# A change to a kernel

A Trainium2 kernel in raw Bass. Each change is traced through the code before it is run; then its result is given, and at the end why.

## The inputs

From the reference program:

~~~python
D_MODEL = 1024
BATCH = 1
SEQ = 128
DEPTH = 2
DEC_BATCH = 1
DEC_SEQ = 1024
PAST_LEN = 128
GRID_W = 64
N_MIXERS = 2
N_HYENA = (DEPTH + 1) // 2
N_SSD = DEPTH // 2
RMS_EPS = 1e-6
HY_SHORT_W = 3
HY_EMB = 33
HY_BANDS = (HY_EMB - 1) // 2
HY_HIDDEN = 64
HY_SHORT_DECAY_FRAC = 0.3
HY_LONG_DECAY_FRAC = 1.5
HY_DECAY_TARGET = 1e-2
HY_MAX_DECAY = math.log(HY_DECAY_TARGET) / HY_SHORT_DECAY_FRAC
HY_MIN_DECAY = math.log(HY_DECAY_TARGET) / HY_LONG_DECAY_FRAC
SSD_D_INNER = 2 * D_MODEL
SSD_HEAD_DIM = 64
SSD_HEADS = SSD_D_INNER // SSD_HEAD_DIM
SSD_GROUPS = 4
SSD_STATE = 128
SSD_CONV_W = 5
SSD_CHUNK = 128
SSD_XBC = SSD_D_INNER + 2 * SSD_GROUPS * SSD_STATE
SSD_IN = SSD_D_INNER + SSD_XBC + 2 * SSD_HEADS
N_EXPERTS = 16
EXPERT_FF = 1024
EC_FACTOR = 2
kernel_name = 'hybrid_hyena_ssd_expert_choice_dit_step'
~~~

The reference program's inputs, by name, type and shape:

~~~text
x_prompt: float32 [1, 128, 1024]
x_sample: float32 [1, 1024, 1024]
state_ssd: float32 [1, 1, 2, 32, 64, 128]
c: float32 [1, 1024]
c_ctx: float32 [1024]
norm_g: float32 [2, 2, 1024]
ada_w: float32 [2, 1024, 6144]
ada_b: float32 [2, 6144]
hy_in_w: float32 [1, 1024, 3072]
hy_in_b: float32 [1, 3072]
hy_short_w: float32 [1, 3, 3072]
hy_short_b: float32 [1, 3072]
hy_f_w1: float32 [1, 33, 64]
hy_f_b1: float32 [1, 64]
hy_f_w2: float32 [1, 64, 64]
hy_f_b2: float32 [1, 64]
hy_f_w3: float32 [1, 64, 2048]
hy_f_freq: float32 [1, 64]
hy_f_bias: float32 [1, 1024]
hy_out_w: float32 [1, 1024, 1024]
ssd_in_w: float32 [1, 1024, 5184]
ssd_conv_w: float32 [1, 5, 3072]
ssd_conv_b: float32 [1, 3072]
ssd_dt_bias: float32 [1, 2, 32]
ssd_A_log: float32 [1, 2, 32]
ssd_D: float32 [1, 32]
ssd_norm_g: float32 [1, 2048]
ssd_out_w: float32 [1, 2048, 1024]
moe_router: float32 [2, 1024, 16]
moe_w_gate: float32 [2, 16, 1024, 1024]
moe_w_up: float32 [2, 16, 1024, 1024]
moe_w_down: float32 [2, 16, 1024, 1024]
final_norm_g: float32 [1024]
~~~

## The kernel

This version passes the check below. Parts that the changes do not touch are left out, as marked.

~~~python
from contextlib import ExitStack
import numpy as np
import concourse.bass as bass
from concourse import mybir
F32 = mybir.dt.float32
F32R = mybir.dt.float32r
U32 = mybir.dt.uint32
ALU = mybir.AluOpType
ACT = mybir.ActivationFunctionType
AX = mybir.AxisListType
P = 128
D = 1024
KD = D // P
TILES = 9
CTX_ROWS = 128
LAT = 1024
TOK = CTX_ROWS + LAT
CTX, LATENT = 0, 1
EPS = 1e-6
HALF = 512
# ... lines 21 to 23 left out
HEADS = 32
# ... lines 25 to 28 left out
Z_TILES = 16
EXPERTS = 16
CAP_LAT = 2 * LAT // EXPERTS
CAP_CTX = 2 * CTX_ROWS // EXPERTS
# ... lines 33 to 36 left out
V_G1, V_A2, V_B2, V_G2 = range(4)
# ... lines 38 to 46 left out
class Chain:
    def __init__(self, eng, sem, base=0):
        self.eng, self.sem, self.base, self.n = eng, sem, base, 0
    def step(self, ins):
        ins.then_inc(self.sem, 1)
        self.n += 1
        return self.base + self.n
    def link(self, ins):
        self.eng.wait_ge(self.sem, self.step(ins))
# ... lines 56 to 62 left out
    def sb(self, name, shape, dt=F32):
        return self.ctx.enter_context(self.nc.sbuf_tensor(self.prefix + name, shape, dt))
# ... lines 65 to 70 left out
def phase_modulation(nc, io, keep):
# ... lines 72 to 74 left out
    with ExitStack() as ctx:
# ... lines 76 to 80 left out
        rows = m.sb("rows", [2, 6 * D])
# ... lines 82 to 86 left out
        pb = m.psum()
# ... lines 88 to 91 left out
        s_ct = m.sem("cond_transposed")
# ... lines 93 to 101 left out
        with nc.Block() as block:
            @block.sync
            def _(sp):
# ... lines 105 to 109 left out
                with sp.Fori(1, COLUMNS // RING) as i:
                    for r in range(RING):
                        sp.wait_ge(s_acc, i * RING + (r - RING + 1))
                        sp.dma_start(w[:, r, :, :], ada[:, 0, :, bass.ds((i * RING + r) * HALF, HALF)]).then_inc(s_w[r], 16)
# ... lines 114 to 117 left out
            def _(act):
# ... lines 119 to 125 left out
                act.wait_ge(s_ct, 1)
# ... lines 127 to 131 left out
            def _(pe):
                pe.wait_ge(keep["s_const"], 16)
                pe.wait_ge(s_c, 32)
                pe.transpose(pb[:, 0, 0:16], cond_rows[:, :], keep["ident"][0:16, 0:16]).then_inc(s_ct, 1)
# ... lines 136 to 148 left out
                for n, cnt in enumerate(keep["param_counts"]):
                    pe.transpose(pb[:, 4 + n // 4, (n % 4) * P:(n % 4) * P + cnt], stage[0:cnt, n, :],
                                 keep["ident"][0:cnt, 0:cnt]).then_inc(s_tr, 1)
                pe.wait_ge(s_back, 32)
                for c in range(2):
                    pe.transpose(pb[:, 6, c * P:c * P + 48], mrows[:, c, :], keep["ident"][0:48, 0:48]).then_inc(s_tr, 1)
            @block.vector
            def _(dve):
                ch = Chain(dve, s_dve)
                ch.link(dve.memset(keep["eps"][:, :], EPS))
                dve.wait_ge(s_bias, 64)
                for layer in range(2):
                    filt.angles(dve, pb, layer)
                    with dve.Fori(layer * COLUMNS // RING // 2, (layer + 1) * COLUMNS // RING // 2) as i:
                        for r in range(RING):
                            dve.wait_ge(s_acc, i * RING + (r + 1))
                            at = bass.ds((i * RING + r) * HALF, HALF)
                            dve.tensor_tensor(rows[:, at], pb[0:2, 1 + r, :], bias[:, at], ALU.add).then_inc(s_row, 1)
                dve.wait_ge(s_row, COLUMNS)
                dve.scalar_tensor_tensor(a_row[:, :], rows[:, 4 * D:5 * D], 1.0, gain[:, :], ALU.add, ALU.mult).then_inc(s_arow, 1)
# ... lines 169 to 177 left out
def modulation_out(sp, io, layer, rows, a_row, mrows, s_out, s_back):
    for which, src in ((V_G1, 2), (V_B2, 3), (V_G2, 5)):
        sp.dma_start(io["vec_dram"][layer, :, which, :], rows[:, src * D:(src + 1) * D]).then_inc(s_out, 16)
    sp.dma_start(io["vec_dram"][layer, :, V_A2, :], a_row[:, :]).then_inc(s_out, 16)
    sp.dma_start(io["mod_dram"][layer], rows[:, :]).then_inc(s_out, 16)
# ... lines 183 to 186 left out
    at = layer * 48
# ... lines 188 to 193 left out
def phase_norm(nc, io, keep, layer):
    x_rows = io["x_dram"].rearrange("(t p) d -> t p d", p=P)
    with ExitStack() as ctx:
# ... lines 197 to 204 left out
        pb = m.psum()
# ... lines 206 to 226 left out
        with nc.Block() as block:
# ... lines 228 to 295 left out
            def _(dve):
# ... lines 297 to 318 left out
                def tile_rest(t):
                    dve.wait_ge(s_hi, t + 1)
                    dve.tensor_tensor(h_lo[:, :, t * P:(t + 1) * P], hf[:, t % 2, :, :],
                                      h_hi[:, :, t * P:(t + 1) * P].bitcast(F32), ALU.subtract).then_inc(s_lo, 1)
# ... lines 323 to 330 left out
def phase_hyena_in(nc, io, keep):
    win = io["hy_in_w"][0].rearrange("(k p) (s j c) -> p k s j c", p=P, s=3, c=P)
    PARTS = (1, 2, 0)
    with ExitStack() as ctx:
# ... lines 335 to 342 left out
        pb = m.psum()
# ... lines 344 to 361 left out
        with nc.Block() as block:
# ... lines 363 to 397 left out
            def _(act):
                def evict(b, n, i):
# ... lines 400 to 404 left out
                    col = 72 + part * 8
# ... lines 406 to 411 left out
                    act.activation(mid[:, pd, :], pad[:, pd, 1:1 + GAPPED], ACT.Identity,
                                   bias=prm[:, 2, bass.ds(i * 2 + (96 + part * 8 + b), 1)],
                                   scale=prm[:, 2, bass.ds(i * 2 + (24 + part * 8 + b), 1)]).then_inc(s_mid, 1)
# ... lines 415 to 446 left out
            def _(dve):
# ... lines 448 to 451 left out
                def rest(b, n, i):
                    q = 3 * b + n
                    dve.wait_ge(s_hi, i * 6 + (q + 1))
                    dve.tensor_tensor(split[:, q % 2, 1, :, :], w[:, b, :, PARTS[n], :],
                                      split[:, q % 2, 0, :, :].bitcast(F32), ALU.subtract).then_inc(s_lo, 1)
                rest(0, 0, 0)
                rest(0, 1, 0)
                def tiles(i, is_last):
                    ch = Chain(dve, s_dve, i * 6)
                    for b in range(2):
                        for n, part in enumerate(PARTS):
# ... lines 463 to 465 left out
                            first = prm[:, 2, bass.ds(i * 2 + (part * 8 + b), 1)]
# ... lines 467 to 488 left out
            def _(pool):
                with pool.Fori(0, 4) as i:
# ... lines 491 to 493 left out
                    for b in range(2):
                        pool.wait_ge(s_ur, i * 6 + 3 * (b + 1))
                        pool.dma_start(u_dram[:, :, bass.ds((i * 2 + b) * P, P)], u_rows[:, b, :, :]).then_inc(s_us[b], 16)
# ... lines 497 to 505 left out
class Filter:
# ... lines 507 to 509 left out
        self.io, self.filt = io, filt
# ... lines 511 to 513 left out
        self.col = m.sb("f_columns", [HY_HID, 5])
# ... lines 515 to 522 left out
    def load(self, eng):
        io, s_in = self.io, self.s_in
# ... lines 525 to 527 left out
        for n, name in enumerate(("hy_f_b1", "hy_f_b2", "hy_f_freq")):
            eng.dma_start(self.col[:, n:n + 1], io[name].rearrange("a h -> h a")).then_inc(s_in, 16)
# ... lines 530 to 534 left out
        for n, (at, width) in enumerate(self.pieces):
# ... lines 536 to 540 left out
    def angles(self, dve, pb, layer):
        ch = Chain(dve, self.s_dve, layer * (2 + len(self.pieces) + 4))
        arg, turns, col = self.arg, self.turns, self.col
# ... lines 544 to 549 left out
        for n, (at, width) in enumerate(self.pieces):
# ... lines 551 to 566 left out
def phase_long_conv(nc, io, keep):
    FW = 2 * 256 + 9 * 256
    with ExitStack() as ctx:
# ... lines 570 to 590 left out
        pb = m.psum()
# ... lines 592 to 613 left out
        DVE_STEPS = 19 + 9 + BLOCKS * 5 + 4 + CT_HALF * 15
        def fcol(group, part, half=0):
# ... lines 616 to 618 left out
        with nc.Block() as block:
            @block.sync
            def _(sp):
                def filter_half(h):
                    at = slice(h * HALF, (h + 1) * HALF)
                    sp.dma_start(delta[:, :], io["deltas"][:, at].partition_broadcast(P)).then_inc(s_half, 16)
# ... lines 625 to 734 left out
            def _(dve):
                tt_ = dve.tensor_tensor
                with dve.Fori(0, 2) as h:
                    ch = Chain(dve, s_dve, h * DVE_STEPS)
                    step = ch.step
                    def done():
                        dve.wait_ge(s_dve, ch.base + ch.n)
# ... lines 742 to 769 left out
                    tt_(zz(1), a, b, ALU.subtract).then_inc(s_zk, 1)
                    step(tt_(zz(2), zz(4), zz(6), ALU.subtract))
                    tt_(zz(3), zz(7), zz(5), ALU.subtract).then_inc(s_zk, 1)
# ... lines 773 to 791 left out
                    tt_(zz(1), a, b, ALU.subtract).then_inc(s_zu, 1)
                    step(tt_(zz(2), x(0), x(2), ALU.subtract))
                    tt_(zz(3), x(3), x(1), ALU.subtract).then_inc(s_zu, 1)
# ... lines 795 to 856 left out
def phase_hyena_out(nc, io, keep):
    x_rows = io["x_dram"].rearrange("(t p) d -> t p d", p=P)
    with ExitStack() as ctx:
# ... lines 860 to 867 left out
        pb = m.psum()
# ... lines 869 to 878 left out
        with nc.Block() as block:
            @block.sync
            def _(sp):
# ... lines 882 to 884 left out
                for c in range(2):
                    sp.dma_start(gate[:, c, :], io["vec_dram"][0, c, V_G1:V_G1 + 1, :].partition_broadcast(P)).then_inc(s_gate, 16)
# ... lines 887 to 895 left out
            def _(act):
# ... lines 897 to 906 left out
                for half in range(2):
                    cols = slice(half * HALF, (half + 1) * HALF)
                    act.wait_ge(s_w[half], 16)
                    act.activation(w_parts[:, 0, :, cols], w[:, :, cols], ACT.Copy).then_inc(s_hi, 1)
# ... lines 911 to 937 left out
            def _(dve):
                def rest_of_weights(half):
                    cols = slice(half * HALF, (half + 1) * HALF)
                    dve.wait_ge(s_hi, 2 * half + 1)
                    dve.tensor_tensor(w_parts[:, 1, :, cols], w[:, :, cols], w_parts[:, 0, :, cols].bitcast(F32), ALU.subtract
                                      ).then_inc(s_lo, 1)
                def rest(t):
                    dve.wait_ge(s_hi, t + 3 if t else 2)
                    dve.tensor_tensor(g_parts[:, t % 2, 1, :, :], g[:, :, t * P:(t + 1) * P],
                                      g_parts[:, t % 2, 0, :, :].bitcast(F32), ALU.subtract).then_inc(s_lo, 1)
# ... lines 948 to 952 left out
                for t in range(TILES):
                    dve.wait_ge(s_mm, t + 1)
                    dve.tensor_tensor(t1[:, t % 2, :], pb[:, 2 * (t % 2):2 * (t % 2) + 2, :].rearrange("p a c -> p (a c)"),
                                      gate[:, CTX if t == 0 else LATENT, :], ALU.mult).then_inc(s_t, 1)
# ... lines 957 to 963 left out
    name, half = (("moe_w_gate", 0), ("moe_w_up", 0), ("moe_w_gate", 1), ("moe_w_up", 1),
                  ("moe_w_down", 0), ("moe_w_down", 1))[j]
    return io[name][layer].rearrange("e (k p) n -> p e k n", p=P)[:, expert, :, half * HALF:(half + 1) * HALF]
class NextModulation:
    COLUMNS = 6 * D // HALF
    def __init__(self, m, io, keep, pb):
        self.io, self.keep, self.pb = io, keep, pb
        self.rows = m.sb("mod_rows", [2, 6 * D])
# ... lines 972 to 989 left out
    def load(self, sp, n):
        ada = self.io["ada_w"].rearrange("l (k p) n -> p l k n", p=P)
        sp.dma_start(self.keep["ring"][:, n % PIECES, :, :], ada[:, 1, :, n * HALF:(n + 1) * HALF]
                     ).then_inc(self.s_w[n % PIECES], 16)
    def load_first(self, sp):
        self.load(sp, 0)
        modulation_in(sp, self.io, 1, self.rows, self.gain, self.s_bias)
# ... lines 997 to 1000 left out
    def product(self, pe, n):
# ... lines 1002 to 1004 left out
        for k in range(KD):
            ins = pe.matmul(self.out_of(n), self.keep["cond_t"][:, k, :], self.keep["ring"][:, n % PIECES, k, :],
# ... lines 1007 to 1013 left out
    def keep_piece(self, pool, n):
# ... lines 1015 to 1017 left out
        at = slice(n * HALF, (n + 1) * HALF)
        pool.tensor_tensor(self.rows[:, at], self.product_[:, n % 2, :], self.rows[:, at], ALU.add).then_inc(self.s_row, 1)
    def gains(self, pool):
        pool.wait_ge(self.s_row, self.COLUMNS)
        pool.tensor_tensor(self.a_row[:, :], self.rows[:, 4 * D:5 * D], self.gain[:, :], ALU.mult).then_inc(self.s_arow, 1)
        pool.wait_ge(self.s_arow, 1)
        pool.tensor_tensor(self.a_row[:, :], self.a_row[:, :], self.gain[:, :], ALU.add).then_inc(self.s_arow, 1)
    def out(self, sp):
        sp.wait_ge(self.s_row, self.COLUMNS)
        sp.wait_ge(self.s_arow, 2)
        modulation_out(sp, self.io, 1, self.rows, self.a_row, self.mrows, self.s_out, self.s_back)
    def turn(self, pe):
        pe.wait_ge(self.s_back, 32)
        for c in range(2):
            pe.transpose(self.pb[:, 1, c * P:c * P + 48], self.mrows[:, c, :], self.keep["ident"][0:48, 0:48]
# ... lines 1033 to 1036 left out
def phase_route(nc, io, keep, layer):
    x_rows = io["x_dram"].rearrange("(t p) d -> t p d", p=P)
    h_rows = io["h_dram"].rearrange("(t p) d -> t p d", p=P)
    with ExitStack() as ctx:
        m = Mem(nc, ctx, f"route{layer}_")
        RING = 3
        xr = m.sb("x", [P, RING, D])
        hr = m.sb("h", [P, 2, D])
        junk = m.sb("junk", [P, D])
        ht = m.sb("ht", [P, 2, KD, P])
        vec = m.sb("vec", [P, 2, 2, D])
        wr = m.sb("router", [P, KD, EXPERTS])
# ... lines 1049 to 1058 stand in the diff
        s_vec = m.sem("vectors_in")
        s_x = [m.sem(f"x_in{b}") for b in range(RING)]
        s_sq = m.sem("squared")
        s_rt = m.sem("root")
        s_dve = m.sem("dve")
        s_h = m.sem("h_ready")
# ... lines 1065 to 1072 left out
        s_ct = m.sem("affinity_kept")
        s_top = m.sem("slots_chosen")
        s_it = m.sem("slots_transposed")
        with nc.Block() as block:
            @block.sync
            def _(sp):
# ... lines 1079 to 1081 left out
                for c in range(2):
                    for n, which in enumerate((V_A2, V_B2)):
                        sp.dma_start(vec[:, c, n, :], io["vec_dram"][layer, c, which:which + 1, :].partition_broadcast(P)
# ... lines 1085 to 1095 left out
                for j in range(PIECES):
                    if nxt:
                        sp.wait_ge(nxt.s_acc, PIECES + j + 1)
                    sp.dma_start(keep["ring"][:, j, :, :], expert_piece(io, layer, j, 0)).then_inc(keep["s_ring"][j], 16)
# ... lines 1100 to 1113 left out
            def _(act):
# ... lines 1115 to 1131 left out
                def exps(t):
                    b = t % 2
                    act.wait_ge(s_mx, t + 1)
                    act.activation(ex[:, b, :], pb[:, 4 + b, 0:EXPERTS], ACT.Exp, bias=st[:, b, 3:4],
# ... lines 1136 to 1148 left out
            def _(pe):
                pe.wait_ge(s_vec, 80)
                def logits(t):
# ... lines 1152 to 1155 left out
                    for k in range(KD):
                        ins = pe.matmul(pb[:, 4 + b, 0:EXPERTS], ht[:, b, k, :], wr[:, k, :],
                                        start=(k == 0), stop=(k == KD - 1))
                    ins.then_inc(s_lg, 1)
                def affinities(t):
                    b = t % 2
                    pe.wait_ge(s_af, t + 1)
                    if t >= 1:
                        pe.wait_ge(s_ct, t)
                    pe.transpose(pb[0:EXPERTS, 6, 0:P], aff[:, b, :], keep["ident"][:, :]).then_inc(s_at, 1)
                for t in range(TILES + 2):
                    if t < TILES:
# ... lines 1168 to 1170 left out
                        for k in range(KD):
                            ins = pe.transpose(pb[:, 2 * (t % 2) + k // 4, (k % 4) * P:(k % 4 + 1) * P],
                                               hr[:, t % 2, k * P:(k + 1) * P], keep["ident"][:, :])
# ... lines 1174 to 1176 left out
                    if t >= 2:
                        affinities(t - 2)
                    if nxt and t % 2 and t < TILES:
                        nxt.product(pe, t // 2)
                if nxt:
                    pe.wait_ge(s_ht, TILES)
# ... lines 1183 to 1190 stand in the diff
                ins.then_inc(s_it, 1)
                if nxt:
                    nxt.turn(pe)
# ... lines 1194 to 1199 stand in the diff
                    dve.wait_ge(s_rt, t + 1)
                    ch.link(dve.reciprocal(st[:, b, 2:3], st[:, b, 1:2]))
                    if t >= 2:
                        dve.wait_ge(s_hs[b], 16 * (t // 2))
                        dve.wait_ge(s_tr, t - 1)
                    ch.link(dve.scalar_tensor_tensor(hr[:, b, :], xr[:, t % RING, :], st[:, b, 2:3], vec[:, c, 0, :],
                                                     ALU.mult, ALU.mult))
                    dve.tensor_tensor(hr[:, b, :], hr[:, b, :], vec[:, c, 1, :], ALU.add).then_inc(s_h, 1)
                def top(t):
                    b = t % 2
                    dve.wait_ge(s_lg, t + 1)
                    dve.tensor_reduce(st[:, b, 3:4], pb[:, 4 + b, 0:EXPERTS], AX.X, ALU.max, negate=True).then_inc(s_mx, 1)
                def soft(t):
                    b = t % 2
                    dve.wait_ge(s_ex, t + 1)
                    ch.link(dve.reciprocal(st[:, b, 5:6], st[:, b, 4:5]))
                    if t >= 2:
                        dve.wait_ge(s_at, t - 1)
# ... lines 1218 to 1224 stand in the diff
                        rows(t + 1)
                    if 1 <= t <= TILES:
                        top(t - 1)
                    if t >= 2:
# ... lines 1229 to 1257 stand in the diff
        xe = m.sb("xe", [P, D])
        xc = m.sb("xc", [CAP_CTX, D])
        xt = m.sb("xt", [P, KD, SLOTS])
        sg = m.sb("sg", [P, 2, SLOTS])
        hid = m.sb("hid", [P, 2, CAP_LAT])
        hid_parts = m.sb("hid_parts", [P, 2, KD, CAP_LAT], F32R)
# ... lines 1264 to 1271 stand in the diff
        s_g2 = m.sem("gates_in")
        s_xe = m.sem("rows_gathered")
        s_tx = m.sem("rows_transposed")
        s_xt = m.sem("xt_ready")
        s_gu = m.sem("gate_up_done")
        s_sg = m.sem("silu_ready")
        s_hid = m.sem("hidden_ready")
        s_hh = m.sem("hidden_leading")
        s_hl = m.sem("hidden_trailing")
        s_wh = m.sem("down_leading")
        s_wl = m.sem("down_trailing")
        s_dn = m.sem("down_done")
        s_yr = m.sem("y_rows_ready")
# ... lines 1285 to 1303 stand in the diff
                def at(table, e, rows=slice(0, P)):
                    return bass.IndirectOffsetOnAxis(ap=keep[table][rows, e:e + 1], axis=0)
                def gather(e):
                    pool.indirect_dma_start(xe[:, :], None, io["h_dram"], at("idx_lat", e)).then_inc(s_xe, 16)
                    pool.indirect_dma_start(xc[:, :], None, io["h_dram"], at("idx_ctx", e, slice(0, CAP_CTX))).then_inc(s_xe, 16)
                gather(0)
# ... lines 1310 to 1323 stand in the diff
                def turn_rows():
                    for k in range(KD):
                        pe.transpose(pb[:, 4 + k // 4, (k % 4) * P:(k % 4 + 1) * P], xe[:, k * P:(k + 1) * P], ident[:, :])
                    for k in range(KD):
                        ins = pe.transpose(pb[:, 6, k * CAP_CTX:(k + 1) * CAP_CTX], xc[:, k * P:(k + 1) * P],
                                           ident[0:CAP_CTX, 0:CAP_CTX])
# ... lines 1330 to 1332 left out
                with pe.Fori(0, EXPERTS) as e:
                    pe.wait_ge(s_xt, e * 3 + 3)
                    for f in range(KD):
                        half, col = f // 4, (f % 4) * P
                        if f % 4 == 0:
                            pe.wait_ge(s_ring[2 * half], e * 16 + 16)
                            pe.wait_ge(s_ring[2 * half + 1], e * 16 + 16)
                        if f >= 2:
                            pe.wait_ge(s_hid, e * 16 + 2 * (f - 1))
                        for j in range(2):
                            for k in range(KD):
                                ins = pe.matmul(pb[:, 2 * (f % 2) + j, 0:SLOTS], ring[:, 2 * half + j, k, col:col + P],
# ... lines 1345 to 1366 stand in the diff
                    act.wait_ge(s_tx, e1)
                    act.activation(xt[:, 0:4, 0:CAP_LAT], pb[:, 4, :].rearrange("p (a c) -> p a c", c=P), ACT.Copy
                                   ).then_inc(s_xt, 1)
                    act.activation(xt[:, 4:8, 0:CAP_LAT], pb[:, 5, :].rearrange("p (a c) -> p a c", c=P), ACT.Copy
                                   ).then_inc(s_xt, 1)
                    act.activation(xt[:, :, CAP_LAT:SLOTS], pb[:, 6, 0:P].rearrange("p (a c) -> p a c", c=CAP_CTX), ACT.Copy
                                   ).then_inc(s_xt, 1)
                def lead(e, half, part):
                    if part == 0:
                        act.wait_ge(s_ring[4 + half], e * 16 + 16)
                    ks = slice(4 * part, 4 * part + 4)
                    act.activation(wd[:, half, 0, ks, :], ring[:, 4 + half, ks, :], ACT.Copy).then_inc(s_wh, 1)
                def hidden(e, f):
                    act.wait_ge(s_hid, e * 16 + (2 * f + 1))
                    act.activation(hid_parts[:, 0, f, :], hid[:, f % 2, :], ACT.Copy).then_inc(s_hh, 1)
                keep_rows(1)
                with act.Fori(0, EXPERTS) as e:
# ... lines 1384 to 1392 left out
                            lead(e, (f - 3) // 2, (f - 3) % 2)
                    keep_rows(e + 2)
            @block.vector
            def _(dve):
                def rest(e, half, part):
                    dve.wait_ge(s_wh, e * 4 + (2 * half + part + 1))
# ... lines 1399 to 1405 stand in the diff
                    for f in range(KD):
                        dve.wait_ge(s_sg, e * 8 + (f + 1))
                        up = pb[:, 2 * (f % 2) + 1, :]
                        dve.tensor_tensor(hid[:, f % 2, :], up[:, 0:CAP_LAT], sg[:, f % 2, 0:CAP_LAT], ALU.mult
                                          ).then_inc(s_hid, 1)
                        dve.tensor_tensor(hid_ctx[:, f, 0:CAP_CTX], up[:, CAP_LAT:SLOTS], sg[:, f % 2, CAP_LAT:SLOTS], ALU.mult
                                          ).then_inc(s_hid, 1)
                        dve.wait_ge(s_hh, e * 8 + (f + 1))
                        dve.tensor_tensor(hid_parts[:, 1, f, :], hid[:, f % 2, :], hid_parts[:, 0, f, :].bitcast(F32),
                                          ALU.subtract).then_inc(s_hl, 1)
                        if f >= 4:
                            rest(e, (f - 4) // 2, f % 2)
# ... lines 1418 to 1435 stand in the diff
        phase_experts(nc, io, keep, layer)
R_DT, R_DA, R_IN, R_W, R_TOT = range(5)
TRI_LE, TRI_GT, TRI_GE, TRI_LT = 1, 2, 3, 4
LAST_TILE = TILES - 1
def phase_ssd_in(nc, io, keep):
# ... lines 1441 to 1443 left out
    with ExitStack() as ctx:
# ... lines 1445 to 1450 left out
        sp_ = m.sb("softplus", [2 * HEADS, 6, TOK])
# ... lines 1452 to 1456 left out
        pb = m.psum()
# ... lines 1458 to 1481 left out
        with nc.Block() as block:
            @block.sync
            def _(sp):
# ... lines 1485 to 1489 left out
                with sp.Fori(1, 5) as i:
                    for b in range(2):
                        sp.wait_ge(s_lo, i * 2 * PER - (PER if b == 0 else 0))
                        sp.dma_start(w[:, b, :, :], win[:, :, bass.ds((i * 2 + b) * HALF, HALF)]).then_inc(s_w[b], 16)
            @block.tensor
            def _(pe):
# ... lines 1496 to 1511 left out
                for which in range(2):
                    for t in range(TILES - 1):
                        ins = pe.transpose(pb[:, 6 + which, t * 64:(t + 1) * 64], sp_[:, which, t * P:(t + 1) * P],
                                           keep["ident"][0:64, 0:64])
                ins.then_inc(s_cum, 1)
                pe.wait_ge(s_kept, 2)
                for which in range(2):
                    ins = pe.transpose(pb[:, 6, which * 64:(which + 1) * 64], sp_[:, which, LAST_TILE * P:TOK],
                                       keep["ident"][0:64, 0:64])
                ins.then_inc(s_cum, 1)
                pe.wait_ge(s_kept, 4)
                for n, (left, back) in enumerate(((TRI_LE, 0), (TRI_GE, 1), (TRI_GT, 0), (TRI_LT, 1), (None, 0), (None, 1))):
# ... lines 1524 to 1532 left out
            def _(act):
                ch = Chain(act, s_act)
                S = lambda n: sp_[:, n, :]
                def lead(b, n, i, first=False):
# ... lines 1537 to 1539 left out
                    if not first:
# ... lines 1541 to 1552 left out
                ch.step(act.activation(hcol[:, 2:3], hcol[:, 1:2], ACT.Exp))
# ... lines 1554 to 1568 left out
                def xbc_tile(b, n, i):
# ... lines 1570 to 1584 left out
                    act.activation(mid[:, q % 2, :], pad[:, q % 2, 2:2 + GAPPED], ACT.Identity,
                                   bias=prm[:, 1, bass.ds(i * 8 + (q - 16), 1)],
                                   scale=prm[:, 0, bass.ds(i * 8 + (2 * XBC_TILES - 16 + q), 1)]).then_inc(s_mid, 1)
# ... lines 1588 to 1597 left out
                for n, (slot, back) in enumerate(((R_IN, 0), (R_IN, 1), (None, 0), (None, 1), (R_TOT, 0), (R_TOT, 1))):
                    act.wait_ge(s_cum, n + 3)
                    cols = slice(back * HEADS, (back + 1) * HEADS)
# ... lines 1601 to 1613 left out
            def _(dve):
                ch = Chain(dve, s_dve)
                S = lambda n: sp_[:, n, :]
                def rest(b, n, i):
                    q = PER * b + n
                    dve.wait_ge(s_hi, i * 2 * PER + (q + 1))
                    dve.tensor_tensor(split[:, q % 2, 1, :, :], w[:, b, :, n * P:(n + 1) * P],
                                      split[:, q % 2, 0, :, :].bitcast(F32), ALU.subtract).then_inc(s_lo, 1)
# ... lines 1622 to 1643 left out
                for b in range(2):
                    for at, width in ((0, 2), (CTX_ROWS + 2, 2), (GAPPED + 2, 2)):
                        dve.memset(pad[:, b, at:at + width], 0.0).then_inc(s_zero, 1)
# ... lines 1647 to 1677 left out
            def _(pool):
                with pool.Fori(0, 2) as i:
                    for q in range(8):
                        pool.wait_ge(s_ev, i * 8 + (q + 1))
                        pool.dma_start(io["z_dram"][:, :, i * 8 + q, :].rearrange("t p c -> p t c"),
                                       out[:, q % 2, 0:TOK].rearrange("p (t c) -> p t c", c=P)).then_inc(s_st[q % 2], 16)
# ... lines 1684 to 1691 left out
GW = INNER // GROUPS
GH = HEADS // GROUPS
# ... lines 1694 to 1697 left out
def phase_states(nc, io, keep):
    XB = 20 * P
    with ExitStack() as ctx:
# ... lines 1701 to 1710 left out
        pb = m.psum()
# ... lines 1712 to 1725 left out
        state, rates, ident = keep["state"], keep["rates"], keep["ident"]
        with nc.Block() as block:
# ... lines 1728 to 1789 left out
            def _(act):
                def rows(b, br):
# ... lines 1792 to 1817 left out
            def _(dve):
# ... lines 1819 to 1827 left out
                with dve.Fori(0, 4) as i:
                    for b in range(2):
# ... lines 1830 to 1834 left out
                        for g in range(GROUPS):
                            h0 = HEADS + g * GH
                            cols = slice(g * GW, (g + 1) * GW)
# ... lines 1838 to 1845 left out
                        for g in range(GROUPS):
                            n = 4 * b + g
                            cols = slice(g * GW, (g + 1) * GW)
# ... lines 1849 to 1861 left out
def phase_scan(nc, io, keep):
    x_rows = io["x_dram"].rearrange("(t p) d -> t p d", p=P)
    with ExitStack() as ctx:
# ... lines 1865 to 1881 left out
        yc = m.sb("yc", [P, Z_TILES, P])
# ... lines 1883 to 1886 left out
        pb = m.psum()
# ... lines 1888 to 1910 left out
        s_yr = m.sem("y_rows_ready")
# ... lines 1912 to 1926 left out
        state, rates, ident, tri, prm = keep["state"], keep["rates"], keep["ident"], keep["tri"], keep["prm"]
        B_T, C_T = 16, 20
        with nc.Block() as block:
            @block.sync
            def _(sp):
# ... lines 1932 to 1941 left out
                for t in range(TILES):
# ... lines 1943 to 1953 left out
                    if t + 2 < TILES:
                        sp.wait_ge(s_yr, t * 4 + 8)
                        sp.dma_start(sbt[:, :], io["sb_dram"][t + 2]).then_inc(s_sb, 16)
            @block.tensor
            def _(pe):
# ... lines 1959 to 1966 left out
                def turn_b(b, c, ctx_chunk):
                    if not ctx_chunk:
                        pe.wait_ge(s_yr, c * 4)
# ... lines 1970 to 1976 left out
                def turn_y(t):
                    pe.wait_ge(s_yr, t * 4 + 4)
# ... lines 1979 to 2007 left out
                def group(g, b, c, ctx_chunk, then=None):
                    if g < 3:
                        segments(g + 1, c)
                    if not ctx_chunk:
                        if g:
                            pe.wait_ge(s_yr, c * 4 + g)
# ... lines 2014 to 2020 left out
                        cols = slice(g * GW, (g + 1) * GW)
                        pe.matmul(pb[:, 5, :], xbc[:, b, C_T + g, :], state[:, cols], start=True, stop=True)
                        pe.matmul(pb[:, 6, :], xbc[:, b, C_T + g, :], sbt[:, cols], start=True, stop=True).then_inc(s_off, 1)
                        pe.wait_ge(s_xw, c * 4 + (g - 3))
                        pe.matmul(pb[:, 7, :], brow[:, g * P:(g + 1) * P], xw[:, :], start=True, stop=True).then_inc(s_con, 1)
                    else:
                        if g:
                            pe.wait_ge(s_yr, g)
# ... lines 2029 to 2061 left out
            def _(act):
                def rows(c, ctx_chunk):
# ... lines 2064 to 2080 left out
                def square(t):
                    act.wait_ge(s_zg, t + 1)
                    act.wait_ge(s_yt, t * 4 + 4)
                    act.activation(sq, yc[:, :, :], ACT.Square).then_inc(s_sq, 1)
# ... lines 2085 to 2104 left out
            def _(pool):
# ... lines 2106 to 2112 left out
                def weigh(g, b, c):
                    cols = slice(g * GW, (g + 1) * GW)
# ... lines 2115 to 2122 left out
                def decay(g, b, c):
                    cols = slice(g * GW, (g + 1) * GW)
# ... lines 2125 to 2144 left out
            def _(dve):
                dve.memset(ones[:, :], 1.0).then_inc(s_one, 1)
                def get_rates(b, c, ctx_chunk):
                    if not ctx_chunk:
                        dve.wait_ge(s_tr, c * 8 - 8)
                        dve.wait_ge(s_yr, c * 4 - 4)
# ... lines 2151 to 2153 left out
                def masks(c):
                    dve.wait_ge(s_cb, c + 1)
                    dve.wait_ge(s_mix, c * 4)
                    for d, left in enumerate((TRI_LE, TRI_GE)):
                        dve.tensor_tensor(cb[:, d, :, :], pb[:, 5, :].rearrange("p (a c) -> p a c", c=P),
                                          tri[:, left:left + 1, :].broadcast_to([P, GROUPS, P]), ALU.mult).then_inc(s_cbm, 1)
                def mixing(g, b, c):
                    for d in range(2):
# ... lines 2162 to 2164 left out
                        for h in range(GH):
                            col = d * HEADS + g * GH + h
# ... lines 2167 to 2169 left out
                def combine(g, b, c, ctx_chunk):
                    cols = slice(g * GW, (g + 1) * GW)
                    if ctx_chunk:
                        dve.wait_ge(s_y, g + 1)
                        dve.tensor_copy(y[:, cols], pb[:, 4, :]).then_inc(s_yr, 1)
                        return
                    dve.wait_ge(s_off, c * 4 + (g - 3))
                    dve.wait_ge(s_yr, c * 4 + g)
# ... lines 2178 to 2187 left out
                    dve.tensor_tensor(state[:, cols], state[:, cols], pb[:, 7, :], ALU.add).then_inc(s_new, 1)
# ... lines 2189 to 2192 left out
                    dve.tensor_tensor(y[:, cols], tmp[:, 0, :], pb[:, 4, :], ALU.add).then_inc(s_yr, 1)
                def gating(bt, t):
# ... lines 2195 to 2205 left out
                    dve.tensor_tensor(yc[:, :, :], yc[:, :, :], zt[:, :, :], ALU.mult).then_inc(s_zg, 1)
# ... lines 2207 to 2210 left out
                def residual(t, cond):
                    dve.wait_ge(s_yr, t * 4 + 4)
# ... lines 2213 to 2237 left out
                def chunk(b, c, first):
# ... lines 2239 to 2245 left out
                    if first:
                        dve.wait_ge(s_pe, c)
                        dve.tensor_copy(gate[:, CTX, :], gate[:, LATENT, :]).then_inc(s_gc, 1)
# ... lines 2249 to 2259 left out
def phase_final(nc, io, keep):
    x_rows = io["x_dram"].rearrange("(t p) d -> t p d", p=P)
    with ExitStack() as ctx:
# ... lines 2263 to 2274 left out
        with nc.Block() as block:
            @block.sync
            def _(sp):
                sp.dma_start(x[:, 0, :], x_rows[0]).then_inc(s_x[0], 16)
                sp.dma_start(g[:, :], io["final_norm_g"].rearrange("(a d) -> a d", a=1).partition_broadcast(P)).then_inc(s_g, 16)
# ... lines 2280 to 2303 left out
def build(nc, io):
    with ExitStack() as ctx:
        m = Mem(nc, ctx)
        tri = m.sb("tri", [P, 5, P])
        keep = {
            "tri": tri, "ident": tri[:, 0, :],
            "eps": m.sb("eps", [P, 1]),
            "cond_t": m.sb("cond_t", [P, KD, 2]),
            "prm": m.sb("prm", [P, 4, 120]),
            "mod": m.sb("mod", [P, 2, 96]),
# ... lines 2314 to 2317 left out
        rows = lambda a: a.rearrange("w (t p) -> (w t) p", p=P)
# ... lines 2319 to 2342 left out
        with ExitStack() as ssd:
            keep["rates"] = ssd.enter_context(nc.sbuf_tensor("rates", [P, TILES, 5, 2 * HEADS], F32))
# ... lines 2345 to 2349 left out
            keep["state"] = ssd.enter_context(nc.sbuf_tensor("state", [P, INNER], F32))
# ... lines 2351 to 2364 left out
        at = np.concatenate([np.arange(n), n - np.arange(n)])
        at[n] = 0
# ... lines 2367 to 2409 left out
    io = {n[3:]: nc.dram_tensor(n, a.shape, F32, kind="ExternalInput").ap() for n, a in arrays.items()}
# ... lines 2411 to 2417 left out
    arrays, io = lay_out(nc, inputs)
# ... lines 2419 to 2421 left out
~~~

## The check

Each version is built for the chip and then run in the instruction-level simulator with its race detector on. The run must end, and the outputs must be finite and agree with the reference within bounds. A version can fail by a data race, a semaphore race, a deadlock, NaN or inf, wrong values, a read of memory that it has not written, or a refusal by the build. The simulator fills memory that was never written with NaN and refuses most reads of bytes that still belong to an earlier tile.

## Change 1, to the kernel above

~~~diff
--- before.py
+++ after.py
@@ -1049,10 +1049,14 @@
         st = m.sb("stats", [P, 2, 8])
         ex = m.sb("ex", [P, 2, EXPERTS])
         aff = m.sb("aff", [P, 2, EXPERTS])
-        cur = m.sb("cur", [EXPERTS, 2, TOK])
-        vals = m.sb("vals", [EXPERTS, CAP_LAT + CAP_CTX])
-        idx = m.sb("idx", [EXPERTS, CAP_LAT + CAP_CTX], U32)
-        idxf = m.sb("idxf", [EXPERTS, CAP_LAT + CAP_CTX])
+        SEG = 64 + EXPERTS
+        cur = m.sb("cur", [SEG, 2, HALF])
+        vals = m.sb("vals", [SEG, CAP_LAT])
+        idx = m.sb("idx", [SEG, CAP_LAT], U32)
+        idxf = m.sb("idxf", [SEG, CAP_LAT])
+        late = m.sb("late_half", [EXPERTS, 2, CAP_LAT])
+        early = m.sb("early_wins", [EXPERTS, CAP_LAT])
+        ctx_top = m.sb("ctx_top", [EXPERTS, 2, CAP_CTX])
         four = m.sb("ctx_slots_four_times", [EXPERTS, 2, 4, 32])
         pb = m.psum()
         nxt = None if layer else NextModulation(m, io, keep, pb)
@@ -1183,8 +1187,8 @@
                     for n in range(TILES // 2, nxt.COLUMNS):
                         nxt.product(pe, n)
                 pe.wait_ge(s_top, 1)
-                pe.transpose(pb[:, 0, 0:EXPERTS], vals[:, 0:P], keep["ident"][0:EXPERTS, 0:EXPERTS])
-                pe.transpose(pb[:, 0, 16:16 + EXPERTS], idxf[:, 0:P], keep["ident"][0:EXPERTS, 0:EXPERTS])
+                pe.transpose(pb[:, 0, 0:EXPERTS], vals[0:EXPERTS, :], keep["ident"][0:EXPERTS, 0:EXPERTS])
+                pe.transpose(pb[:, 0, 16:16 + EXPERTS], idxf[0:EXPERTS, :], keep["ident"][0:EXPERTS, 0:EXPERTS])
                 for n in range(2):
                     ins = pe.transpose(pb[:, 0, 32 + 16 * n:48 + 16 * n], four[:, n, :, :].rearrange("e a b -> e (a b)"),
                                        keep["ident"][0:EXPERTS, 0:EXPERTS])
@@ -1194,6 +1198,7 @@
             @block.vector
             def _(dve):
                 ch = Chain(dve, s_dve)
+                ch.link(dve.memset(cur[:, 0, :], -1.0))
                 dve.wait_ge(s_vec, 80)
                 def rows(t):
                     b, c = t % 2, CTX if t == 0 else LATENT
@@ -1218,7 +1223,8 @@
                     dve.tensor_scalar(aff[:, b, :], ex[:, b, :], st[:, b, 5:6], None, ALU.mult).then_inc(s_af, 1)
                 def kept(t):
                     dve.wait_ge(s_at, t + 1)
-                    dve.tensor_copy(cur[:, 0, t * P:(t + 1) * P], pb[0:EXPERTS, 6, 0:P]).then_inc(s_ct, 1)
+                    row, col = (64, 0) if t == 0 else (32 * ((t - 1) // 4), (t - 1) % 4 * P)
+                    dve.tensor_copy(cur[row:row + EXPERTS, 0, col:col + P], pb[0:EXPERTS, 6, 0:P]).then_inc(s_ct, 1)
                 rows(0)
                 for t in range(TILES + 2):
                     if t + 1 < TILES:
@@ -1229,29 +1235,41 @@
                         soft(t - 2)
                         kept(t - 2)
                 dve.wait_ge(s_ct, TILES)
-                for at, width, first, cap in ((CTX_ROWS, LAT, 0, CAP_LAT), (0, CTX_ROWS, CAP_LAT, CAP_CTX)):
-                    for r in range(cap // 8):
-                        now, then = cur[:, r % 2, at:at + width], cur[:, 1 - r % 2, at:at + width]
-                        eight = slice(first + 8 * r, first + 8 * r + 8)
-                        ch.link(dve.max(vals[:, eight], now))
-                        ch.step(dve.max_index(idx[:, eight], vals[:, eight], now))
-                        ch.link(dve.match_replace(then, vals[:, eight], now, -1.0))
+                for r in range(CAP_LAT // 8):
+                    now, then = cur[:, r % 2, :], cur[:, 1 - r % 2, :]
+                    eight = slice(8 * r, 8 * r + 8)
+                    ch.link(dve.max(vals[:, eight], now))
+                    ch.step(dve.max_index(idx[:, eight], vals[:, eight], now))
+                    ch.link(dve.match_replace(then, vals[:, eight], now, -1.0))
                 ch.link(dve.tensor_copy(idxf[:, :], idx[:, :]))
+                ch.step(dve.tensor_copy(late[:, 0, :], vals[32:32 + EXPERTS, ::-1]))
+                ch.step(dve.tensor_scalar(late[:, 1, :], idxf[32:32 + EXPERTS, ::-1], float(HALF), None, ALU.add))
+                ch.step(dve.tensor_copy(ctx_top[:, 0, :], vals[64:SEG, 0:CAP_CTX]))
+                ch.link(dve.tensor_copy(ctx_top[:, 1, :], idxf[64:SEG, 0:CAP_CTX]))
+                first = slice(0, EXPERTS)
+                ch.step(dve.tensor_tensor(early[:, :], vals[first, :], late[:, 0, :], ALU.is_ge))
+                ch.link(dve.tensor_tensor(idxf[first, :], idxf[first, :], late[:, 1, :], ALU.subtract))
+                ch.step(dve.tensor_tensor(vals[first, :], vals[first, :], late[:, 0, :], ALU.max))
+                ch.link(dve.tensor_tensor(idxf[first, :], idxf[first, :], early[:, :], ALU.mult))
                 ch.link(dve.memset(four[:, :, :, :], 0.0))
-                for n, table in enumerate((vals, idxf)):
-                    ins = dve.tensor_copy(four[:, n, :, 0:CAP_CTX], table[:, P:].unsqueeze(1).broadcast_to([EXPERTS, 4, CAP_CTX]))
-                    if n == 0:
-                        ch.link(ins)
-                ins.then_inc(s_top, 1)
+                for n in range(2):
+                    ch.step(dve.tensor_copy(four[:, n, :, 0:CAP_CTX],
+                                            ctx_top[:, n, :].unsqueeze(1).broadcast_to([EXPERTS, 4, CAP_CTX])))
+                ch.link(dve.tensor_tensor(idxf[first, :], idxf[first, :], late[:, 1, :], ALU.add))
+                dve.memset(early[0:1, 0:1], 0.0).then_inc(s_top, 1)
                 dve.memset(keep["idx_lat"][:, EXPERTS:], 0)
                 dve.memset(keep["idx_ctx"][:, EXPERTS:], 0)
                 dve.wait_ge(s_it, 1)
                 dve.tensor_copy(keep["gate_lat"][:, :], pb[:, 0, 0:EXPERTS])
                 dve.tensor_scalar(keep["idx_lat"][:, 0:EXPERTS], pb[:, 0, 16:16 + EXPERTS], float(CTX_ROWS), None, ALU.add)
                 dve.tensor_copy(keep["gate_ctx"][:, :], pb[:, 0, 32:32 + EXPERTS])
-                dve.tensor_copy(keep["idx_ctx"][:, 0:EXPERTS], pb[:, 0, 48:48 + EXPERTS])
+                dve.tensor_copy(keep["idx_ctx"][:, 0:EXPERTS], pb[0:CAP_CTX, 0, 48:48 + EXPERTS])
+                for j in range(4):
+                    dve.tensor_scalar(keep["idx_quarter"][:, j, :], pb[0:CAP_CTX, 0, 48:48 + EXPERTS], 4.0, float(j),
+                                      ALU.mult, ALU.add)
                 if nxt:
                     nxt.columns(dve)
+QUARTER = D // 4
 def phase_experts(nc, io, keep, layer):
     with ExitStack() as ctx:
         m = Mem(nc, ctx, f"moe{layer}_")
@@ -1264,8 +1282,9 @@
         hid_ctx = m.sb("hid_ctx", [P, KD, 32])
         wd = m.sb("down_parts", [P, 2, 2, KD, HALF], F32R)
         yr = m.sb("yr", [P, D])
-        yc = m.sb("yc", [P, D])
-        g2 = m.sb("g2", [P, 2, D])
+        yc = m.sb("yc", [P, QUARTER])
+        g2 = m.sb("g2", [P, D])
+        g2c = m.sb("g2_ctx", [P, QUARTER])
         pb = m.psum()
         ring = keep["ring"]
         s_ring = keep["s_ring"]
@@ -1285,19 +1304,21 @@
         s_sc = m.sem("scattered")
         s_zero = m.sem("ctx_padding_zero")
         ident = keep["ident"]
-        LAT_BANK, CTX_BANK = (7, 4), (5, 6)
+        LAT_BANK, CTX_BANK = (7, 4), 5
         with nc.Block() as block:
             @block.sync
             def _(sp):
-                for c in range(2):
-                    sp.dma_start(g2[:, c, :], io["vec_dram"][layer, c, V_G2:V_G2 + 1, :].partition_broadcast(P)
+                sp.dma_start(g2[:, :], io["vec_dram"][layer, LATENT, V_G2:V_G2 + 1, :].partition_broadcast(P)).then_inc(s_g2, 16)
+                for j in range(4):
+                    sp.dma_start(g2c[32 * j:32 * j + 32, :],
+                                 io["vec_dram"][layer, CTX, V_G2:V_G2 + 1, j * QUARTER:(j + 1) * QUARTER].partition_broadcast(32)
                                  ).then_inc(s_g2, 16)
                 with sp.Fori(1, EXPERTS) as e:
                     for j in range(PIECES):
                         if j < 4:
                             sp.wait_ge(s_gu, e * 8 - (4 if j < 2 else 0))
                         else:
-                            sp.wait_ge(s_dn, e * 2 - (1 if j == 4 else 0))
+                            sp.wait_ge(s_dn, e * 3 - 1)
                         sp.dma_start(ring[:, j, :, :], expert_piece(io, layer, j, e)).then_inc(s_ring[j], 16)
             @block.gpsimd
             def _(pool):
@@ -1310,14 +1331,17 @@
                 for e in range(EXPERTS):
                     pool.wait_ge(s_tx, e + 1)
                     gather(e + 1)
-                    pool.wait_ge(s_yr, e * 4 + 4)
+                    if e:
+                        pool.wait_ge(s_sc, e * 80)
+                    pool.wait_ge(s_yr, e * 3 + 2)
+                    for j in range(4):
+                        pool.indirect_dma_start(io["x_dram"].rearrange("t (a c) -> (t a) c", a=4),
+                                                bass.IndirectOffsetOnAxis(ap=keep["idx_quarter"][:, j, e:e + 1], axis=0),
+                                                yc[32 * j:32 * j + CAP_CTX, :], None, compute_op=ALU.add).then_inc(s_sc, 16)
+                    pool.wait_ge(s_yr, e * 3 + 3)
                     pool.indirect_dma_start(io["x_dram"], at("idx_lat", e), yr[:, :], None, compute_op=ALU.add
                                             ).then_inc(s_sc, 16)
-                    for j in range(4):
-                        rows = slice(32 * j, 32 * j + CAP_CTX)
-                        pool.indirect_dma_start(io["x_dram"], at("idx_ctx", e, slice(0, CAP_CTX)), yc[rows, :], None, compute_op=ALU.add
-                                                ).then_inc(s_sc, 16)
-                        pool.wait_ge(s_sc, e * 80 + 16 * (j + 2))
+                pool.wait_ge(s_sc, EXPERTS * 80)
                 pool.wait_ge(s_xe, (EXPERTS + 1) * 32)
             @block.tensor
             def _(pe):
@@ -1345,22 +1369,25 @@
                                                 xt[:, k, :], start=(k == 0), stop=(k == KD - 1))
                         ins.then_inc(s_gu, 1)
                     pe.wait_ge(s_xe, e * 32 + 64)
-                    pe.wait_ge(s_yr, e * 4)
+                    pe.wait_ge(s_yr, e * 3)
                     turn_rows()
                     pe.wait_ge(s_hl, e * 8 + 8)
                     for half in range(2):
                         pe.wait_ge(s_wl, e * 4 + (2 * half + 2))
                         for k in range(KD):
                             for a, b in ((0, 0), (0, 1), (1, 0)):
-                                pe.matmul(pb[:, LAT_BANK[half], :], hid_parts[:, a, k, :], wd[:, half, b, k, :],
-                                          start=(k == 0 and a + b == 0), stop=(k == KD - 1 and a == 1))
+                                ins = pe.matmul(pb[:, LAT_BANK[half], :], hid_parts[:, a, k, :], wd[:, half, b, k, :],
+                                                start=(k == 0 and a + b == 0), stop=(k == KD - 1 and a == 1))
+                        ins.then_inc(s_dn, 1)
                         if half == 0:
                             pe.wait_ge(s_xt, e * 3 + 6)
-                        for k in range(KD):
-                            j = k % 4
-                            ins = pe.matmul(pb[32 * j:32 * j + 32, CTX_BANK[half], :], hid_ctx[:, k, :], ring[:, 4 + half, k, :],
-                                            start=(k < 4), stop=(k >= 4))
-                        ins.then_inc(s_dn, 1)
+                            pe.wait_ge(s_wl, e * 4 + 4)
+                            for k in range(KD):
+                                for j in range(4):
+                                    ins = pe.matmul(pb[32 * j:32 * j + 32, CTX_BANK, 0:QUARTER], hid_ctx[:, k, :],
+                                                    ring[:, 4 + j // 2, k, j % 2 * QUARTER:(j % 2 + 1) * QUARTER],
+                                                    start=(k == 0), stop=(k == KD - 1))
+                            ins.then_inc(s_dn, 1)
             @block.scalar
             def _(act):
                 def keep_rows(e1):
@@ -1399,7 +1426,7 @@
                     ks = slice(4 * part, 4 * part + 4)
                     dve.tensor_tensor(wd[:, half, 1, ks, :], ring[:, 4 + half, ks, :], wd[:, half, 0, ks, :].bitcast(F32),
                                       ALU.subtract).then_inc(s_wl, 1)
-                dve.wait_ge(s_g2, 32)
+                dve.wait_ge(s_g2, 80)
                 dve.memset(hid_ctx[:, :, :], 0.0).then_inc(s_zero, 1)
                 dve.wait_ge(s_zero, 1)
                 with dve.Fori(0, EXPERTS) as e:
@@ -1418,18 +1445,21 @@
                     dve.wait_ge(s_sc, e * 80)
                     for half in range(2):
                         cols = slice(half * HALF, (half + 1) * HALF)
-                        dve.wait_ge(s_dn, e * 2 + (half + 1))
+                        dve.wait_ge(s_dn, e * 3 + (2 * half + 1))
                         dve.scalar_tensor_tensor(yr[:, cols], pb[:, LAT_BANK[half], :], keep["gate_lat"][:, bass.ds(e, 1)],
-                                                 g2[:, LATENT, cols], ALU.mult, ALU.mult).then_inc(s_yr, 1)
-                        dve.scalar_tensor_tensor(yc[:, cols], pb[:, CTX_BANK[half], :], keep["gate_ctx"][:, bass.ds(e, 1)],
-                                                 g2[:, CTX, cols], ALU.mult, ALU.mult).then_inc(s_yr, 1)
+                                                 g2[:, cols], ALU.mult, ALU.mult).then_inc(s_yr, 1)
+                        if half == 0:
+                            dve.wait_ge(s_dn, e * 3 + 2)
+                            dve.scalar_tensor_tensor(yc[:, :], pb[:, CTX_BANK, 0:QUARTER], keep["gate_ctx"][:, bass.ds(e, 1)],
+                                                     g2c[:, :], ALU.mult, ALU.mult).then_inc(s_yr, 1)
 def mixture(nc, io, keep, layer):
     with ExitStack() as ctx:
         m = Mem(nc, ctx, f"mix{layer}_")
         keep["ring"] = m.sb("ring", [P, PIECES, KD, HALF])
         keep["s_ring"] = [m.sem(f"weights_in{j}") for j in range(PIECES)]
         keep["idx_lat"] = m.sb("idx_lat", [P, EXPERTS + 1], U32)
-        keep["idx_ctx"] = m.sb("idx_ctx", [P, EXPERTS + 1], U32)
+        keep["idx_ctx"] = m.sb("idx_ctx", [CAP_CTX, EXPERTS + 1], U32)
+        keep["idx_quarter"] = m.sb("idx_quarter", [CAP_CTX, 4, EXPERTS], U32)
         keep["gate_lat"] = m.sb("gate_lat", [P, EXPERTS])
         keep["gate_ctx"] = m.sb("gate_ctx", [P, EXPERTS])
         phase_route(nc, io, keep, layer)
~~~

### Trace

1. The hunks, in order.
- Route buffers: `cur` becomes [80, 2, 512], `vals`/`idx`/`idxf` [80, 128]; new `late`, `early`, `ctx_top`.
- PE: the final transposes read `vals[0:16]`, `idxf[0:16]`.
- DVE: new `memset(cur[:, 0, :], -1.0)`.
- `kept`: writes `cur` at partitions 64, 0 or 32.
- Top-k: one loop of 16 rounds, then a merge; `s_top` moves to a memset of `early[0:1, 0:1]`; `idx_ctx` has 16 partitions; `idx_quarter` is written.
- Experts buffers: `yc` [128, 256], `g2` [128, 1024], new `g2c`.
- SP: five loads on `s_g2`; `CTX_BANK = 5`; the ring wait becomes `s_dn >= e*3 - 1`.
- Pool: four context scatters, then the latent scatter; new `s_sc`, `s_yr` waits.
- PE: three `s_dn` increments per expert; context matmuls in bank 5, columns 0:256.
- DVE: `s_g2 >= 80`; three `s_yr` increments per expert.
- `mixture`: `idx_ctx` shrinks, `idx_quarter` is added.

2. Is all of `cur` written before it is read? The linked memset covers plane 0. `kept` places t=0 at (64, 0), t=1 at (0, 0), t=4 at (0, 384), t=5 at (32, 0), t=8 at (32, 384). `s_ct >= 9` precedes round 0, whose `match_replace` fills plane 1 on all 80 partitions. Context rows hold 128 positive affinities and 384 entries of -1, so their first 16 picks have indices below 128. Filler rows 16:32 and 48:64 of `vals` are read only by the loop itself. Closed by the memset.

3. Is the merge right? Rows 0:16 give A, the descending top 128 of latent tokens 0..511. `late[:, 0]` is the second half's list reversed. Elementwise max of A[i] and B[127-i] yields the top 128 of the union. The index is (a - l) * early + l with l = index + 512, exact in fp32. The later `+ CTX_ROWS` gives rows 128..1151.

4. Are the same-engine dependencies of the merge ordered? `link` waits for the whole count, so it covers earlier `step`s. The `late` and `ctx_top` writes end in a link. `early` (step) and the subtract (link) finish before `max` overwrites `vals[first]` and before the multiply reads `early`. The memset of `four` is linked, the two copies into it are covered by the last link, and the memset carrying `s_top` comes after that wait. Every two-input instruction has both SBUF inputs at partition 0, which satisfies the start-partition check given in the Trainium skill, "VectorE: DVE Perf Modes". The reversed reads have step -1 on a single source.

5. `idx_quarter` = 4 * index + j addresses `x_dram` viewed as [4608, 256]; the largest value is 4*127 + 3 = 511. It reads `pb[0:16, 0, 48:64]` after `s_it >= 1`. Partition 32j + s of `gate_ctx` holds slot s, matching `yc[32*j:32*j+16]`. The DVE writes it in the route block, beside `idx_lat`.

6. Counts per expert. `s_dn`: latent half 0 gives 3e+1, context 3e+2, latent half 1 3e+3. The DVE waits 3e+1, 3e+2, 3e+3 and raises `s_yr` to 3e+1 (`yr` low), 3e+2 (`yc`), 3e+3 (`yr` high). For e=15 both end at 48. Pool waits `s_yr >= 3e+2` before reading `yc` and `3e+3` before `yr`. `s_g2` receives 5 * 16 = 80 and is waited only at 80.

7. Can different increments meet an `s_sc` wait? Five DMAs per expert give 80. All waits are now multiples of 80: 80, 160, ... 1280. Pool issues expert e's scatters only after `s_sc >= e*80`, so no later increment fills an earlier count. The removed per-j wait ordered four adds onto the same rows; now the four cover disjoint quarter rows of tokens 0..127, and the latent scatter covers tokens 128 and up. The Trainium skill, "DMA: Bandwidth & Descriptors", forbids an accumulating DMA beside another access of the same bytes; no bytes are shared here. The five destinations are all written as the whole tensor, and the printed lines do not show whether the detector uses the resolved indices; the passing code already had the latent scatter and context scatter j=0 in flight together.

8. Ring refill. For expert e the SP overwrites pieces 4 and 5 after `s_dn >= 3e - 1` = 3(e-1) + 2, the context matmuls of e-1: values 2, 23 (e=8), 44 (e=15). Who else reads `ring[:, 5]`? ACT `lead` and DVE `rest`. The new `pe.wait_ge(s_wl, e*4+4)` precedes the context matmuls, `rest` raises `s_wl` after waiting on `s_wh`, so both are done. Latent half 1 reads only `wd` and `hid_parts`. The PE's own read of `ring[:, 4:6]` is ordered after the load through `s_ring`, `s_wh`, `s_wl`. No cycle arises: the four `rest` calls (f=4..7) come before any DVE wait on `s_dn`.

9. PSUM banks. `turn_rows` writes 4, 5, 6 after `s_yr >= 3e`, which covers all three DVE reads of banks 7, 5, 4 for e-1. ACT `keep_rows(e+2)` reads 4, 5, 6 and brings `s_xt` to 3e+6; the PE waits for that before writing bank 5 (context) and bank 4 (half 1). Bank 7 is written after `s_yr >= 3e`. While the DVE reads 7 the PE writes 5 and then 4; while it reads 5 the PE writes 4. ACT's next read of 4..6 waits on `s_tx`, behind the next `turn_rows`. No two engines meet in one bank.

10. Four groups interleave in bank 5, each with `start=(k == 0)` on partitions 32j..32j+32. The Trainium skill, "PSUM — Partial Sum Buffer", states that a starting matmul clears bits per bank and written quadrant, and that groups in different quadrants are independent. Quarter j uses `ring[:, 4 + j//2]`, columns (j%2)*256, which is output columns 256j..256j+256, matching `g2c[32j:]`. Summing all eight k in one group replaces the earlier sum spread over four scatters. All 128 partitions of columns 0:256 are written, and the DVE reads exactly those; `hid_ctx` padding is zeroed.

11. Reuse of `yr`, `yc`: the DVE waits `s_sc >= e*80` before rewriting either. `xe`/`xc` waits are unchanged; lines 1330 to 1332, 1384 to 1392 are left out. SBUF shrinks in the experts phase and in `cur`.

12. No printed line leads to a fault. The riskiest new access is the refill of `ring[:, 5]` at `s_dn >= e*3 - 1`, closed by `pe.wait_ge(s_wl, e * 4 + 4)`. Next come the five concurrent accumulating scatters, closed by disjoint rows and `pool.wait_ge(s_sc, e * 80)`. Remaining doubt lies in the builder's acceptance of the reversed operands and of the offset slice `idx_quarter[:, j, e:e+1]`. The version is expected to pass.

Verdict before the run: it passes the check (chance of passing: 72 in 100).

### Result

The version passed the check. It also gave the right result on a Trainium2 chip.

## Why change 1 passed

A near version failed with a data race:

~~~text
RaceCondition: Single-core race (core 0)
WRITE(mix0_ring) without proper synchronization with prior op READ(mix0_ring) which is DVE instruction #749, but this WRITE is only synchronized with DVE instructions through #748. The current op is SDMA packets on HWDGE queue of SP (qSPDynamicHW) engines 0,1,2,3,4,5,6,7,8,9,10,11,12,13,14,15 (#172 on engine 0).
Prior Instruction I-5584 : DVE TensorTensor wait:S[moe0_down_leading]>=R[DVE_tmp_5581] out=[dt.float32r@moe0_down_parts_set+14336:[[16384, 128], [1, 2048]]] in=[dt.float32@mix0_ring_set+22528:[[24576, 128], [1, 2048]], dt.float32@moe0_down_parts_set+10240:[[16384, 128], [1, 2048]]] op=AluOpType.subtract  update:S[moe0_down_trailing]++1
[cut]
~~~

From that version to this one:

~~~diff
--- before.py
+++ after.py
@@ -1382,4 +1382,5 @@
                         if half == 0:
                             pe.wait_ge(s_xt, e * 3 + 6)
+                            pe.wait_ge(s_wl, e * 4 + 4)
                             for k in range(KD):
                                 for j in range(4):
~~~

The weakest place is the refill of ring piece 5. The change moves SP's wait for both down pieces to `sp.wait_ge(s_dn, e * 3 - 1)`, which is the context matmuls of the previous expert, issued inside `half == 0`. In the old code piece 5 waited for `s_dn >= e * 2`, raised in half 1 behind `s_wl >= e * 4 + 4`. That protection is gone, and `pe.wait_ge(s_wl, e * 4 + 4)` before the context matmuls restores it: all four `rest` reads, and through `s_wh` the `lead` reads, finish before that increment.

The near version lacks this line, so of the DVE's reads of the ring the increment comes only behind those covered by `s_wl >= e * 4 + 2` and `s_hl >= e * 8 + 8`. The DVE raises the latter count just before the last `rest`, which fits the message: synchronised through #748, while the read is #749. The message names a SP DMA write to `mix0_ring` against I-5584, the `rest` subtract. Its input offset 22528 = 5*4096 + 4*512 is piece 5, k = 4..7, so `rest(e, 1, 1)`. The write's address is cut, but it must overlap this read, and the only printed SP write to piece 5 in this phase is the refill with `j = 5`.

The rule comes from the message and from the Trainium skill, "Trainium Architecture — The Big Picture": unsynchronised concurrent access to the same memory is a real hazard. On a chip the next expert's weights could enter `wd` (not run). This version also gave the right result on a chip.

The trace in hindsight. The forecast was right. Step 8 decided it: it named `pe.wait_ge(s_wl, e*4+4)` as the line that protects `ring[:, 5]` from the refill at `s_dn >= 3e - 1`, and step 12 ranked that access first. The result settles the doubts of steps 7 and 12: the build accepts the `::-1` operands and the slice `idx_quarter[:, j, e:e+1]`, and the detector accepts five scatters in flight. Step 7 left the detector's treatment of indices open; step 11 rested on left-out lines for `xe`, `xc` and the ACT loop, and step 9 on the left-out increment of `s_tx`.

To carry over. When a refill DMA's wait is moved to an earlier increment of a semaphore, list every engine that reads the buffer being refilled and check that the incrementing instruction is ordered after the last read of each.
